# A change to a kernel

A Trainium2 kernel in Tile. Each change is traced through the code before it is run; then its result is given, and at the end why.

## The inputs

From the reference program:

~~~python
D_MODEL = 1024
BATCH = 1
SEQ = 1024
DEPTH = 1
GRID_W = 64
CTX_LEN = 256
CHUNK = 128
Q_BLOCK = 128
EPS = 1e-6
ROPE_THETA = 10000.0
N_MOD = 6
A_HEADS = 4
A_HEAD_DIM = 64
A_WIDTH = A_HEADS * A_HEAD_DIM
ATT_Q_HEADS = 8
ATT_KV_HEADS = 2
ATT_HEAD_DIM = 64
ATT_REP = ATT_Q_HEADS // ATT_KV_HEADS
ATT_WIDTH = ATT_Q_HEADS * ATT_HEAD_DIM
ATT_KV_WIDTH = ATT_KV_HEADS * ATT_HEAD_DIM
ATT_SCALE = ATT_HEAD_DIM ** -0.5
ROPE_AXIS_DIM = ATT_HEAD_DIM // 2
ROPE_AXIS_FREQS = ROPE_AXIS_DIM // 2
C_WIDTH = 256
D_MIX = A_WIDTH + ATT_WIDTH + C_WIDTH
D_FF = 2816
OFF_AU = 0
OFF_AV = OFF_AU + A_WIDTH
OFF_Q = OFF_AV + A_WIDTH
OFF_K = OFF_Q + ATT_WIDTH
OFF_V = OFF_K + ATT_KV_WIDTH
OFF_CB = OFF_V + ATT_KV_WIDTH
OFF_CC = OFF_CB + C_WIDTH
OFF_CH = OFF_CC + C_WIDTH
D_IN = OFF_CH + C_WIDTH
kernel_name = "hybrid_parallel_heads_diffusion_trunk"
_first_inputs = setup_inputs
~~~

The reference program's inputs, by name, type and shape:

~~~text
x: float32 [1, 1024, 1024]
c: float32 [1, 1024]
ctx: float32 [1, 256, 1024]
c_ctx: float32 [1024]
w_mod: float32 [1, 1024, 6144]
b_mod: float32 [1, 6144]
norm1_g: float32 [1, 1024]
w_in: float32 [1, 1024, 2048]
q_norm_g: float32 [1, 64]
k_norm_g: float32 [1, 64]
gmlp_w: float32 [1, 4, 128, 128]
gmlp_b: float32 [1, 4, 128]
conv_c_w: float32 [1, 3, 256]
w_out: float32 [1, 1024, 1024]
norm2_g: float32 [1, 1024]
ffn_up: float32 [1, 1024, 5632]
ffn_conv_w: float32 [1, 3, 5632]
ffn_down: float32 [1, 2816, 1024]
final_g: float32 [1024]
~~~

## The kernel

This version passes the check below. Parts that the changes do not touch are left out, as marked.

~~~python
from contextlib import ExitStack
import concourse.bass as bass
import concourse.tile as tile
from concourse import mybir
from concourse.masks import make_identity
from concourse._compat import with_exitstack
F32 = mybir.dt.float32
F32R = mybir.dt.float32r
AF = mybir.ActivationFunctionType
ALU = mybir.AluOpType
AX = mybir.AxisListType
PSUM = bass.MemoryType.PSUM
P = 128
# ... lines 14 to 25 stand in the diff
QD = 1
NQ = 1
PST = 3
GB0 = 10.3
AC0 = 11.3
WO0 = (11.5, 13, 15, 15.1)
X0 = ("c0 a0 b0 p0 e0 z0 a1 b1 p1 e1 z1", "c1 a2 b2 p2 e2 z2 a3 b3 p3 e3 z3", "")
# ... lines 33 to 49 left out
GF = (0, 1)
# ... lines 51 to 55 left out
MLAG = 8
# ... lines 57 to 67 left out
):
# ... lines 69 to 82 left out
    V, S = Engine("V", nc.vector), Engine("S", nc.scalar)
    G, T = Engine("G", nc.gpsimd), Engine("T", nc.tensor)
    def dma(o, i):
        return tc.keep_in_program_order(nc.sync.dma_start(o, i))
# ... lines 87 to 90 left out
    def pool(name, side=None):
        return tc.tile_pool(name=name, bufs=1, side=side, reuse_waits="tile")
    psb = {}
    def b1(name, n=512):
        pl, tag, bufs = psb["b1"]
        return pl.tile([P, n], F32, name=name, tag=tag, bufs=bufs)
    def b2(name):
        return psb["b2"].tile([P, 1024], F32, name=name, tag="b2", bufs=2)
    psp_ctx = ExitStack()
# ... lines 100 to 110 stand in the diff
    mhalf = const.tile([P, 16], F32, name="mhalf")
    G.memset(mhalf, -0.5)
    def rstd_gen(ss, n, width, pl, name, eng=V):
        v = pl.tile([P, width], F32, name=f"v_{name}", tag="rs_v", bufs=4)
        y = pl.tile([P, width], F32, name=f"y_{name}", tag="rs_y", bufs=4)
        t = pl.tile([P, width], F32, name=f"t_{name}", tag="rs_t", bufs=4)
# ... lines 117 to 134 left out
    at = 16
    small = []
    for nm, ap, n in (
        ("bm", b_mod, 48), ("n1", norm1_g, 8),
        ("n2", norm2_g, 8), ("cw", conv_c_w, 6), ("gb", gmlp_b, 4),
    ):
# ... lines 141 to 151 left out
    scT = const.tile([P, 8, 2], F32, name="scT")
# ... lines 153 to 160 left out
    modB = const.tile([P, KB, 2], F32, name="modB")
    mod2 = const.tile([P, 3, KB], F32, name="mod2")
    A2 = const.tile([P, KB], F32, name="A2")
    ones = const.tile([P, 2], F32, name="ones")
    V.memset(ones, 1.0)
    PASS = ((0, 0), (0, 1), (1, 0))
    def split3(hi, lo, src):
# ... lines 168 to 173 stand in the diff
    def vecs2():
        pv = b1("pv2")
        T.transpose(pv[:, 0:NV - 16], vr[0:NV - 16, :], ident[0:NV - 16, 0:NV - 16])
        V.tensor_copy(vT[:, 16:NV], pv[:, 0:NV - 16])
        bm = rows["bm"]
        V.tensor_scalar(bm1, vT[:, bm + 8:bm + 16], 1.0, None, ALU.add)
    sel = const.tile([4, 2], F32, name="sel")
    V.tensor_tensor(sel, ident[0:4, 0:2], ident[0:4, 2:4], ALU.add)
    def mod_tail(j, half, acc):
        for q in range(4):
            w_ = raw(f"w2_{j}{half}{q}").rearrange("p (k n) -> p k n", k=2)
            c0 = (2 + j) * D + half * 512
            dma(w_, w_mod[q * 256:(q + 1) * 256, c0:c0 + 512]
                .rearrange("(k p) n -> p k n", p=P))
            for kk in range(2):
                k = 2 * q + kk
                if k == 0:
                    G.tensor_scalar(acc, w_[:, kk, :], scT[:, k, 0:1], 1.0,
                                    ALU.mult, ALU.mult)
                else:
                    V.scalar_tensor_tensor(acc, w_[:, kk, :], scT[:, k, 0:1], acc,
# ... lines 195 to 209 stand in the diff
                         start=True, stop=True)
            b0 = rows["bm"] + 16 + 8 * j + 4 * half
            V.tensor_tensor(mod2[:, j, 4 * half:4 * half + 4],
                            pm_[:, 0:8].rearrange("p (q t) -> p q t", t=2)[:, :, 0],
                            vT[:, b0:b0 + 4], ALU.add)
        mlast.append(last)
    mlast = []
    def mod_run(js, acc, lag):
        n, at = 0, []
        for j in js:
            for half in range(2):
                for _ in mod_tail(j, half, acc(f"mac{j}{half}")):
                    n += 1
                    yield
                    if at and n >= at[0] + lag:
                        at.pop(0)
                        mlast.pop(0)()
                at.append(n)
        while mlast:
            n += 1
            yield
            if n >= at[0] + lag:
                at.pop(0)
                mlast.pop(0)()
    def fill(n):
        for _ in range(n):
            next(mfill, None)
    tps = {}
    Qt = [[None, None], [None, None]]
    Kt = [None, None]
    def scores(tb, g):
        hf, i = tb // 4, tb % 4
        pl = []
        st = sm[(2 * tb + g) % 4]
        box = {}
# ... lines 245 to 253 left out
        def lat_mm(h, n):
            if n == 0:
                box["sl"] = tps["pst"].tile([P, NT], F32, name=f"sl{tb}{g}{h}", tag="sl", bufs=2)
            sl = box["sl"]
# ... lines 258 to 263 left out
        def top(h):
            V.tensor_reduce(v(0, h), box["sl"], axis=AX.X, op=ALU.max, negate=True)
            V.tensor_tensor(v(2, h), v(0, h), v(1, h), ALU.min)
            box["sl", h] = box["sl"]
        def soft(h):
            if h == 0:
                if (tb, g) == (0, 0):
                    box["pc"] = raw("pc00").rearrange("p (h n) -> p h n", h=4)
                else:
                    box["pc"] = tps["tp"].tile([P, 4, NC_], F32, name=f"pc{tb}{g}", tag="pc",
# ... lines 274 to 280 stand in the diff
            S.activation(box["pc"][:, h, :], box["sc"][:, h % 2, :], AF.Exp, bias=v(2, h),
                         accum_out=v(4, h))
        def norm(h):
            V.tensor_tensor(v(5, h), v(3, h), v(4, h), ALU.add)
            V.reciprocal(v(6, h), v(5, h))
            for t_ in (box["pc"][:, h, :], pl[h + 1]):
                G.tensor_scalar(t_, t_, v(6, h), 1.0, ALU.mult, ALU.mult)
        ops = {"c": ctx_mm, "a": lambda h: lat_mm(h, 0), "b": lambda h: lat_mm(h, 1),
               "p": top, "e": soft, "z": norm}
        def item(t):
            for o in t.split():
                ops[o[0]](int(o[1]))
# ... lines 293 to 302 stand in the diff
            return wk.tile([P, 2, 256], F32R, name=name, tag="ws", bufs=12)
        def w1k(name, n=256, dt=F32, tag="w1k", bufs=6):
# ... lines 305 to 311 stand in the diff
            return [t_[:, j, :] for j in range(2)]
        def norm_x(*a):
            for _ in norm_gen(*a):
                pass
        def norm_gen(tiles, at, nm, sq, sc):
            n = len(tiles)
            jnk = {e: wk.tile([P, 1024], mybir.dt.bfloat16, name=f"jnk{nm}{e}", tag="ws", bufs=12)
                   for e in sorted(set(sq))}
            for i, t_ in enumerate(tiles):
                acc = ss1[:, at + i:at + i + 1]
# ... lines 322 to 324 left out
                    V.scalar_tensor_tensor(jnk["V"], t_, 1.0, t_, ALU.mult, ALU.mult,
                                           accum_out=acc)
            yield
            rg = rstd_gen(ss1[:, at:at + n], D, n, wk, f"x{nm}")
# ... lines 329 to 331 left out
            for i, t_ in enumerate(tiles):
                if sc[i] == "S":
                    S.activation(t_, t_, AF.Copy, scale=r[:, i:i + 1])
# ... lines 335 to 342 stand in the diff
        tmph = {}
        def x_tr(nm, tiles, kb):
            pt = b1(f"pt{nm}{kb}")
            for i, t_ in enumerate(tiles):
                T.transpose(pt[:, i * P:(i + 1) * P], t_[:, kb * P:(kb + 1) * P], ident)
# ... lines 348 to 354 stand in the diff
            if on_pool == "G":
                G.tensor_scalar(hi, tmp, 1.0, 1.0, ALU.mult, ALU.mult)
            elif on_pool == "V":
                V.tensor_copy(hi, tmp)
            else:
                S.copy(hi, tmp)
            sub_lo(lo, tmp, hi)
# ... lines 362 to 383 left out
        c4 = wk.tile([P, KB, 4], F32R, name="c4")
        S.copy(c4[:, :, 0:2], scT)
# ... lines 386 to 392 stand in the diff
                    .rearrange("(k p) n -> p k n", p=P))
            wraw[kb] = wt
        whl = {}
        def gsplit(kb, j):
# ... lines 397 to 403 stand in the diff
        def gemv(kb):
            if kb in GF:
                pm = b1(f"pm{kb}")
                pj = pm[0:2, 0:256].rearrange("p (j n) -> p j n", j=2)
                for k in range(KB):
                    T.matmul(pj, scT[:, k, :], wraw[kb][:, :, k, :],
                             start=k == 0, stop=k == KB - 1)
# ... lines 411 to 418 left out
        def mod_kb(kb, pm):
            n, sl = (2, ident[0:2, 0:2]) if kb in GF else (4, sel)
# ... lines 421 to 425 left out
            V.tensor_scalar(modB[:, kb, :], pm[:, 256:258], vec("bm", kb), None, ALU.add)
# ... lines 427 to 454 left out
        def kk(kb):
# ... lines 456 to 479 left out
        for t in range(2, KB + 2):
# ... lines 481 to 496 left out
            if t == WKV:
                w_kv, wrest = w_group(1024, w_raw)
                for k in range(t - 1):
                    kk(k)
            if t > WKV:
                if t == WKV + 1:
                    wrest()
                kk(t - 2)
# ... lines 505 to 511 stand in the diff
        dma(gqk[:, 1, :], k_norm_g.partition_broadcast(P))
        V.tensor_scalar(gqk[:, 0, :], gqk[:, 0, :], 0.125, None, ALU.mult)
# ... lines 514 to 520 stand in the diff
                                gqk[:, i, :].unsqueeze(1).broadcast_to([P, 8, 64]), ALU.mult)
                for a in range(2):
# ... lines 523 to 525 left out
                    G.tensor_tensor(hv(rt[:, i, 1]), hv(csn[:, 1]),
                                    gs.unsqueeze(1).broadcast_to([P, 8, 2, 16]), ALU.mult)
# ... lines 528 to 569 left out
        def kv_post(pre, nm, tb, kdst):
# ... lines 571 to 576 left out
            def tail():
                pk = b1(f"pk{nm}")
                for g in range(2):
                    T.transpose(pk[:, g * P:(g + 1) * P], kd[:, g * P:(g + 1) * P], ident)
# ... lines 581 to 583 left out
            pend.append(tail)
        def k_lat(tb):
# ... lines 586 to 604 stand in the diff
            if kb < KB:
                px = x_tr("b", xt[1], kb)
                h_evac("b", px, 512, kb, 0, hsl(1, kb, 0), hsl(1, kb, 1), HI1[kb])
            elif kb - KB < CX:
                c_x(kb - KB)
# ... lines 610 to 615 left out
        for kb in range(CX, 2):
            c_x(kb)
        kv_post(*chains.pop(0))
        for tb in range(4, 8):
# ... lines 620 to 623 left out
        for kb in range(2, KB + 2):
# ... lines 625 to 634 left out
        for tb in range(2):
            pre = kv_pre(pts[tb], f"c{tb}", VC[:, tb])
            chains.append((pre, f"c{tb}", None, k_ctx(tb)))
        def d_part(pt, w, j, hf, kbs):
            for kb in kbs:
                for a, b in PASS:
# ... lines 641 to 647 stand in the diff
            pts = [b1(f"p{nm}{j}{hf}") for j, hf in QUAD[:2]]
            for kbs in (range(4), range(4, KB)):
# ... lines 650 to 657 left out
        def t_run(nm, w, n):
            pts = [b1(f"p{nm}{tb}", 256) for tb in range(n)]
            for kbs in (range(4), range(4, KB)):
# ... lines 661 to 664 left out
                        yield pts[tb]
            for tb in range(n, 8):
# ... lines 667 to 673 stand in the diff
                nxt()
            S.copy(ch[:, j, hf * 512:(hf + 1) * 512], pt)
            if chains:
                kv_post(*chains.pop(0))
# ... lines 678 to 680 left out
        def q_group(g, nxt, nxt_col):
            res, mids = None, []
# ... lines 683 to 689 stand in the diff
                hg = head_rope(*pre, 4, 0, f"q{g}{tb}", tb)
                q3, rb = next(hg)
# ... lines 692 to 708 left out
                pend.append(q_tail)
                if tb == 5:
                    res = w_group(nxt_col)
            if mids:
# ... lines 713 to 719 stand in the diff
            flush(2 - i if i < 2 else 0)
            sl = ch[:, j, hf * 512:(hf + 1) * 512]
            V.tensor_tensor(sl, sl, pt, ALU.mult)
            fill(FILL)
            if hf == 1:
                z, y = ch[:, j, :], cmT[:, j, :]
                V.tensor_scalar(y, z, vec("cw", 2 + j), None, ALU.mult)
                V.scalar_tensor_tensor(y[:, 1:], z[:, :-1], vec("cw", j), y[:, 1:],
                                       ALU.mult, ALU.add)
                V.scalar_tensor_tensor(y[:, :-1], z[:, 1:], vec("cw", 4 + j), y[:, :-1],
                                       ALU.mult, ALU.add)
# ... lines 731 to 739 stand in the diff
            S.activation(vv, pt, AF.Gelu_apprx_tanh)
            v3 = vv.rearrange("p (h d) -> p h d", h=4)
            mu = wk.tile([P, 4], F32, name=f"mu{tb}", tag="ssq", bufs=6)
            V.tensor_reduce(mu, v3, axis=AX.X, op=ALU.add)
            V.tensor_scalar(mu, mu, -1.0 / 64, None, ALU.mult)
            V.tensor_tensor(v3, v3, mu.unsqueeze(2).broadcast_to([P, 4, 64]), ALU.add)
# ... lines 746 to 756 left out
        for tb, pt in enumerate(t_run("av", w_av, NAV)):
# ... lines 758 to 766 left out
        while lns:
            for g_ in list(lns):
                if next(g_, 1):
# ... lines 770 to 776 stand in the diff
                w_cb, nxt = w_group(1280)
            if tb == 7:
                nxt()
            if tb == 3:
                gwT = [ws(f"gwT{l}").rearrange("p a n -> p (a n)") for l in range(2)]
                pg = b1("pg")
# ... lines 783 to 785 left out
        for h in range(4):
            pt = b1(f"pgm{h}")
            for i, (a, b) in enumerate(PASS):
                T.matmul(pt, gwT[a][:, h * P:(h + 1) * P],
                         (vh, vl)[b][:, h].rearrange("p c d -> p (c d)"),
                         start=i == 0, stop=i == 2)
# ... lines 792 to 798 stand in the diff
                T.transpose(pt[:, i * P:(i + 1) * P], u[:, hf * 4 + i, j * P:(j + 1) * P], ident)
            S.copy(aT[:, j, hf * 512:(hf + 1) * 512], pt)
        for j, hf in QUAD:
            a_tr(j, hf)
        QUAD[1:3] = QUAD[2:0:-1]
        for i, ((j, hf), pt) in enumerate(zip(QUAD, d_run("cb", w_cb))):
            sl = cmT[:, j, hf * 512:(hf + 1) * 512]
            V.tensor_tensor(sl, sl, pt, ALU.mult)
            if i == 1:
# ... lines 808 to 810 left out
                pst = tps["pst"] = ps_ctx.enter_context(
                    tc.tile_pool(name="pst", bufs=1, space=PSUM, reuse_waits="tile"))
# ... lines 813 to 816 left out
    gbp = ctx.enter_context(tc.tile_pool(name="gbp", bufs=1, side="right", reuse_waits="tile"))
    gB = [gbp.tile([P, 1024], F32, name="gB0", tag="gB0", bufs=1), None]
    def make_gB0():
        for half in range(2):
            pb = b1(f"pgb0{half}")
# ... lines 822 to 827 left out
    def make_acm(hf, tiles):
        for i, src in ((0, aT), (2, cmT)):
            split3(tiles[0][:, i:i + 2, :], tiles[1][:, i:i + 2, :],
                   src[:, :, hf * 512:(hf + 1) * 512])
        acm[hf] = tiles
    wos = []
    def w_out_part(i):
        n2, q = i // 4, i % 4
        r = raw(f"wo{i}").rearrange("p (k n) -> p k n", k=2)
        dma(r, w_out[q * 256:(q + 1) * 256, n2 * 512:(n2 + 1) * 512]
# ... lines 838 to 852 stand in the diff
            box = {}
            def tr_step(kb):
# ... lines 855 to 863 left out
            def av_step(kb):
                if kb == AVF:
                    box["acc"] = pst.tile([P, 512], F32, name=f"acc{tb}{g}", tag="acc", bufs=1)
                acc = box["acc"]
# ... lines 868 to 871 left out
            def fin(_):
                acc = box["acc"]
# ... lines 874 to 887 left out
        for n in range(len(prog), 20 * len(prog)):
            u_, at = n // len(prog), n % len(prog)
# ... lines 890 to 902 left out
    def psum_main():
        ps_ctx.close()
        psm = ctx.enter_context(tc.tile_pool(name="psm", bufs=1, space=PSUM, reuse_waits="tile"))
        psb["b1"] = (psm, "b1", 8)
    drp = ctx.enter_context(tc.tile_pool(name="drp", bufs=1, space=bass.MemoryType.DRAM))
    xf = ctx.enter_context(pool("xf", "right"))
# ... lines 909 to 931 stand in the diff
    def mixl(kb, l, tb):
        hf, i = tb // 4, tb % 4
        if kb < 2:
            t_ = acm[hf][l][:, kb, :]
        elif kb < 6:
            t_ = att[hf][l][:, kb - 2, :]
        else:
            t_ = acm[hf][l][:, kb - 4, :]
        return t_[:, i * P:(i + 1) * P]
    def o_mm(n2, tb):
        pt = b1(f"po{n2}{tb}")
        for kb in range(KB):
            w_ = wos[4 * n2 + kb // 2]
            for a, b in PASS:
                T.matmul(pt, mixl(kb, a, tb), w_[:, b, kb % 2, :],
                         start=kb == 0 and a == b, stop=kb == KB - 1 and a == 1)
        sl = x1(tb)[:, n2 * 512:(n2 + 1) * 512]
        V.tensor_tensor(sl, sl, pt, ALU.add)
    rs2 = {}
    xs = {}
    def stats2(tb):
# ... lines 953 to 959 stand in the diff
    def h_raw(hf, kb, dst):
        pt = b1(f"p2_{hf}{kb}")
        for i in range(4):
# ... lines 963 to 971 stand in the diff
        else:
            S.copy(hi, src)
        sub_lo(lo, src, hi)
    raw0 = [None, None]
# ... lines 976 to 1012 stand in the diff
            rs.append(r)
        return rs[0][:, 0], rs[1][:, 0], rs[0][:, 1], rs[1][:, 1]
    class Pair:
        def __init__(self, n):
            self.n = n
            self.ps, self.m, self.w = {}, {}, {}
# ... lines 1019 to 1023 left out
        def split(self, k, src):
            t_ = self.w[k] = w4(f"w{k}_{self.n}", [P, 2, 4, P])
            S.copy(t_[:, 0], src)
            sub_lo(t_[:, 1], src, t_[:, 0])
        def load(self):
            if self.a is None:
                self.a = dict(zip(("A11", "A12", "A21", "A22"), up_load(self.n)))
        def prep(self):
            if self.sum:
                return
            self.load()
            a_ = self.a
            self.weights("M1", True)
            s1 = self.sum["M5"] = self.s("S1")
            G.tensor_tensor(s1, a_["A21"], a_["A22"], ALU.add)
            G.tensor_tensor(a_["A21"], a_["A11"], a_["A21"], ALU.subtract)
            G.tensor_tensor(a_["A11"], s1, a_["A11"], ALU.subtract)
            self.sum["M7"], self.sum["M6"] = a_["A21"], a_["A11"]
        def weights(self, k, first=False):
            if k in self.w:
                return
            if not first:
                self.prep()
            if k in self.w:
                return
            a_ = self.a
            if k == "M3":
                self.weights("M2")
                G.tensor_tensor(a_["A12"], a_["A12"], a_["A11"], ALU.subtract)
                self.sum[k] = a_["A12"]
            src = {"M1": "A11", "M2": "A12", "M4": "A22"}.get(k)
            self.split(k, a_[src] if src else self.sum[k])
# ... lines 1056 to 1058 left out
        def mm(self, k, steps=range(4)):
            self.weights(k)
            bk = self.BANK[k]
            if bk not in self.ps:
                self.ps[bk] = b1(f"p{bk}{self.n}")
            first = k in ("M1", "M6", "M5")
            ps, t_ = self.ps[bk], self.w[k]
            for i in steps:
                hm = Hm[self.RHS[k], i // 2]
                for a, b in PASS:
                    T.matmul(ps, t_[:, a, i, :], hm[:, i % 2, b, :],
                             start=first and i == 0 and a == b,
                             stop=i == 3 and a == 1, skip_group_check=not first)
            if 3 in steps:
# ... lines 1073 to 1079 stand in the diff
            S.copy(self.m["1"], self.ps["X"])
# ... lines 1081 to 1098 stand in the diff
            if n % 2:
# ... lines 1100 to 1106 stand in the diff
                V.scalar_tensor_tensor(y_[:, 1:], src[:, :-1], fcw[:, cb:cb + 1], y_[:, 1:],
                                       ALU.mult, ALU.add)
                V.scalar_tensor_tensor(y_[:, :-1], src[:, 1:], fcw[:, 88 + cb:89 + cb],
                                       y_[:, :-1], ALU.mult, ALU.add)
            S.activation(yg, yg, AF.Silu)
# ... lines 1112 to 1118 stand in the diff
            psum_main()
        if tb < PST:
            psb["b1"] = (pst, "sl", 2) if tb % 3 else (pst, "sc", 1)
        o_mm(0, tb)
        if tb >= OF0:
# ... lines 1124 to 1175 stand in the diff
        n, k = seq[at]
        if k == "M2" and n + 1 < NF:
# ... lines 1178 to 1183 stand in the diff
        g = t2(f"g{j}{hf}")
# ... lines 1185 to 1207 stand in the diff
    def d_mm(j, i, n2, tiles):
        if (i, n2) not in po:
            po[i, n2] = b1(f"pd{i}{n2}")
        gt, wt = tiles
        for a, b in PASS:
            T.matmul(po[i, n2], gt[:, a, i * P:(i + 1) * P], wt[:, b, n2 * 512:(n2 + 1) * 512],
# ... lines 1214 to 1224 stand in the diff
        r = rstd_from(ssf, D, 1, xf, f"fin{tb}")
        for n2 in range(2):
            cs = slice(n2 * 512, (n2 + 1) * 512)
            V.scalar_tensor_tensor(x1(tb)[:, cs], x1(tb)[:, cs], r, fg[:, cs],
                                   ALU.mult, ALU.mult)
            dma(out[tb * P:(tb + 1) * P, cs], x1(tb)[:, cs])
    ss7 = xf.tile([P, 3], F32, name="ss7")
    def final_half(n2, cs):
        sl = x1(7)[:, cs]
# ... lines 1234 to 1245 left out
    BOTH = [(i, n2) for i in range(4) for n2 in range(2)]
    last = []
    for j in range(NF):
        ts = early[j] if j < len(early) else d_load0(j)
        if j < 2 or j >= NF - 4:
            last.append(ts)
# ... lines 1252 to 1259 stand in the diff
                        d_mm(k, i, n2, last[k])
                last.clear()
        elif j < NF - 4:
            for i, n2 in BOTH:
                d_mm(j, i, n2, ts)
# ... lines 1265 to 1271 stand in the diff
        for k, ts in enumerate(last):
            d_mm(NF - 4 + k, i, n2, ts)
        evac(i, n2)
    late = []
    for j in range(NF):
        if j < NF - LATE:
# ... lines 1278 to 1284 stand in the diff
            final(j)
        if j < NF - LATE:
            for i, n2 in BOTH:
                d_mm(j, i, n2, ts)
        else:
            late.append(ts)
# ... lines 1291 to 1294 left out
        for n2 in range(2):
# ... lines 1296 to 1322 left out
def kernel(**inputs):
# ... lines 1324 to 1332 left out
    for name, a in data:
        arrays[f"in_{name}"] = a
        args.append(nc.dram_tensor(f"in_{name}", a.shape, mybir.dt.from_np(a.dtype),
                                   kind="ExternalInput").ap())
    args.append(nc.dram_tensor("out_x", (NT, D), F32, kind="ExternalOutput").ap())
# ... lines 1338 to 1341 left out
~~~

## The check

Each version is built for the chip and then run in the instruction-level simulator with its race detector on. The run must end, and the outputs must be finite and agree with the reference within bounds. A version can fail by a data race, a semaphore race, a deadlock, NaN or inf, wrong values, a read of memory that it has not written, or a refusal by the build. The simulator fills memory that was never written with NaN and refuses most reads of bytes that still belong to an earlier tile. Tile gives a tile its slot at its first write; tiles of one tag take their slots in the order in which the code first writes them, while other ready work may be reordered; a deadlock over slots is found when the kernel is built.

## Change 1, to the kernel above

~~~diff
--- before.py
+++ after.py
@@ -14,12 +14,13 @@
 D = 1024
 NT = 1024
 NC_ = 256
-NB8 = 18
 NT2 = 7
 NW4 = 7
-NWR = 3
+NWR = 6
 AHEAD = 3
 LATE = 6
+GW0 = 4
+RAMP = "M1_0 M1_1 H0 C0 H1 M1_2 M2_0 C1 S0 P2 H2 C2 S1 H3 M2_1 C3 M2_2 S2 S3"
 KB = 8
 DFF = 2816
 NF = DFF // P
@@ -100,11 +101,11 @@
     psb["b1"] = (psp_ctx.enter_context(tc.tile_pool(name="psp", bufs=1, space=PSUM)), "b1", 8)
     const = ctx.enter_context(tc.tile_pool(name="const", bufs=1))
     wrp = ctx.enter_context(tc.tile_pool(name="wrp", bufs=1))
-    big = ctx.enter_context(tc.tile_pool(name="big", bufs=1))
+    mxp = ctx.enter_context(tc.tile_pool(name="mxp", bufs=1))
     def raw(name):
         return wrp.tile([P, 1024], F32, name=name, tag="wr", bufs=NWR)
-    def b8(name, shape, dt=F32R):
-        return big.tile(shape, dt, name=name, tag="b8", bufs=NB8)
+    def mx(name, shape, dt=F32R):
+        return mxp.tile(shape, dt, name=name, tag="mx", bufs=8)
     ident = const.tile([P, P], F32, name="ident")
     make_identity(nc, ident)
     sm = [const.tile([P, 32], F32, name=f"sm{i}") for i in range(4)]
@@ -168,6 +169,8 @@
         S.copy(hi, src)
         sub_lo(lo, src, hi)
     kvq = ctx.enter_context(tc.tile_pool(name="kvq", bufs=1))
+    def kq(name, shape, dt=F32R):
+        return kvq.tile(shape, dt, name=name, tag="kq", bufs=7)
     KC = kvq.tile([P, 2, 2, NC_], F32R, name="KC", tag="kc", bufs=1)
     VC = kvq.tile([P, 2, 2, P], F32R, name="VC")
     bm1 = const.tile([P, KB], F32, name="bm1")
@@ -195,15 +198,6 @@
                                            ALU.mult, ALU.add)
             yield
         def last():
-            if j == 3:
-                pb = b1(f"pgb1{half}")
-                T.matmul(pb, ones[:, 0:1].broadcast_to([P, P]), acc, start=True, stop=True)
-                sl = t2(f"g2_{half}")
-                dma(sl, b_mod[40 + 4 * half:44 + 4 * half, :].rearrange("a n -> (a n)")
-                    .partition_broadcast(P))
-                V.tensor_tensor(sl, sl, pb, ALU.add)
-                dma(g2d[:, half * 512:(half + 1) * 512], sl)
-                return
             pm_ = b1(f"pm2_{j}{half}")
             for q in range(4):
                 T.matmul(pm_[:, 2 * q:2 * q + 2], acc[:, q * P:(q + 1) * P], ones,
@@ -274,7 +268,7 @@
                                                bufs=2)
                 pl.append(box["pc"])
             if h % 2 == 0:
-                box["pp"] = pp_tile(f"pp{tb}{g}{h}", h)
+                box["pp"] = hp.tile([P, 2, NT], F32, name=f"pp{tb}{g}{h}", tag="h0", bufs=4)
             p_ = box["pp"][:, h % 2, :]
             pl.append(p_)
             S.activation(p_, box.pop(("sl", h)), AF.Exp, bias=v(2, h), accum_out=v(3, h))
@@ -293,10 +287,6 @@
         return item, pl
     h_ctx = ExitStack()
     hp = h_ctx.enter_context(tc.tile_pool(name="hp", bufs=1))
-    def pp_tile(name, h):
-        if h:
-            return b8(name, [P, 2, NT], F32)
-        return hp.tile([P, 2, NT], F32, name=name, tag="h0", bufs=2)
     with ExitStack() as p_ctx:
         wk = p_ctx.enter_context(tc.tile_pool(name="wk", bufs=1))
         def ws(name):
@@ -305,7 +295,7 @@
             return wk.tile([P, n], dt, name=name, tag=tag, bufs=bufs)
         ss1 = wk.tile([P, 10], F32, name="ss1")
         def load_x(name, src, i):
-            t_ = b8(f"{name}{i}", [P, 2, 1024], F32)
+            t_ = kq(f"{name}{i}", [P, 2, 1024], F32)
             for j in range(2):
                 r0 = (2 * i + j) * P
                 dma(t_[:, j, :], src[r0:r0 + P, :])
@@ -335,8 +325,7 @@
                 else:
                     (V if sc[i] == "V" else G).tensor_scalar(t_, t_, r[:, i:i + 1], 1.0, ALU.mult,
                                                              ALU.mult)
-        hT = [[hp.tile([P, 4, 512], F32R, name=f"hT0_{i}", tag="h0", bufs=2) if i < 2 else
-               b8(f"hT0_{i}", [P, 4, 512]) for i in range(4)],
+        hT = [[hp.tile([P, 4, 512], F32R, name=f"hT0_{i}", tag="h0", bufs=4) for i in range(4)],
               [None] * 4]
         def hsl(half, kb, lo):
             return hT[half][2 * lo + kb // 4][:, kb % 4, :]
@@ -348,7 +337,7 @@
             return pt
         def h_evac(nm, pt, n, kb, who, hi, lo, on_pool):
             if kb % 4 == 0:
-                tmph[nm] = b8(f"tmp{nm}{kb}", [P, 4, 512], F32)
+                tmph[nm] = mx(f"tmp{nm}{kb}", [P, 4, 512], F32)
             tmp = tmph[nm][:, kb % 4, 0:n]
             S.activation(tmp, pt[:, 0:n], AF.Identity,
                          bias=modB[:, kb, who:who + 1], scale=modA[:, kb, who:who + 1])
@@ -386,7 +375,7 @@
         sub_lo(c4[:, :, 2:4], scT, c4[:, :, 0:2])
         wraw = {}
         def gemv_load(kb):
-            wt = b8(f"wm_{kb}", [P, 2, KB, P], F32)
+            wt = kq(f"wm_{kb}", [P, 2, KB, P], F32)
             for j in range(2):
                 w_ = wt[:, j]
                 dma(w_, w_mod[:, j * D + kb * P:j * D + (kb + 1) * P]
@@ -397,7 +386,7 @@
             if kb >= KB or kb in GF:
                 return
             if j == 0:
-                whl[kb] = [b8(f"wm{l}_{kb}", [P, KB, 2 * P]) for l in range(2)]
+                whl[kb] = [mx(f"wm{l}_{kb}", [P, KB, 2 * P]) for l in range(2)]
             hl = whl[kb]
             split3(hl[0][:, :, j * P:(j + 1) * P], hl[1][:, :, j * P:(j + 1) * P],
                    wraw[kb][:, j])
@@ -505,7 +494,7 @@
         order(ORD[2])
         load_b()
         xc = load_x("xc", cx, 0)
-        csg = b8("csn", [P, 2048], F32)
+        csg = mx("csn", [P, 2048], F32)
         csn = csg[:, 0:1024].rearrange("p (a b d) -> p a b d", a=2, b=8)
         gqk = csg[:, 1024:1152].rearrange("p (a d) -> p a d", a=2)
         dma(gqk[:, 0, :], q_norm_g.partition_broadcast(P))
@@ -514,7 +503,7 @@
         dma(csn[:, 0], cos_t.rearrange("(b p) d -> p b d", p=P))
         dma(csn[:, 1], sin_t.rearrange("(b p) d -> p b d", p=P))
         norm_b()
-        rt = b8("rt", [P, 2, 2, 8, 64], F32)
+        rt = mx("rt", [P, 2, 2, 8, 64], F32)
         def rope_tables():
             for i in range(2):
                 G.tensor_tensor(rt[:, i, 0], csn[:, 0],
@@ -586,19 +575,19 @@
             return lambda g: (Kt[g][:, 0, tb * P:(tb + 1) * P], Kt[g][:, 1, tb * P:(tb + 1) * P])
         def k_ctx(tb):
             return lambda g: (KC[:, g, 0, tb * P:(tb + 1) * P], KC[:, g, 1, tb * P:(tb + 1) * P])
-        Vt = b8("V", [P, 8, 2, P])
+        Vt = kq("V", [P, 8, 2, P])
         chains = []
         for tb in range(4):
             pre = kv_pre(pts[tb], f"l{tb}", Vt[:, tb])
             chains.append((pre, f"l{tb}", tb, k_lat(tb)))
         for i in range(4):
-            hT[1][i] = b8(f"hT1_{i}", [P, 4, 512])
+            hT[1][i] = mx(f"hT1_{i}", [P, 4, 512])
         pts = [b1(f"pkl{tb}", 256) for tb in range(4, 8)]
         hC = []
         def c_x(kb):
             if not hC:
-                Kt[:] = [b8(f"K{g}", [P, 2, 1024]) for g in range(2)]
-                hC.extend(b8(f"hC{i}", [P, KB, NC_]) for i in range(2))
+                Kt[:] = [kq(f"K{g}", [P, 2, 1024]) for g in range(2)]
+                hC.extend(kq(f"hC{i}", [P, KB, NC_]) for i in range(2))
             px = x_tr("c", xc, kb)
             h_evac("c", px, NC_, kb, 1, hC[0][:, kb, :], hC[1][:, kb, :], HI2[kb])
         for kb in range(KB + 2):
@@ -641,7 +630,7 @@
                     T.matmul(pt, w(kb, a)[:, j * P:(j + 1) * P], hsl(hf, kb, b),
                              start=kb == 0 and a == b, stop=kb == KB - 1 and a == 1)
         order("")
-        macc = b8("macc", [P, 4, 512], F32)
+        macc = mx("macc", [P, 4, 512], F32)
         mfill = mod_run((0,), lambda nm: macc[:, int(nm[-1]), :], 2)
         QUAD = [(j, hf) for j in range(2) for hf in range(2)]
         def d_run(nm, w):
@@ -667,7 +656,7 @@
                 pt = b1(f"p{nm}{tb}", 256)
                 tok_mm(pt, lhs_tok(tb), w)
                 yield pt
-        ch = b8("ch", [P, 2, 1024], F32)
+        ch = mx("ch", [P, 2, 1024], F32)
         w_q = [None, None]
         for i, ((j, hf), pt) in enumerate(zip(QUAD, d_run("ch", w_ch))):
             if i == 3:
@@ -683,7 +672,7 @@
             for tb, pt in enumerate(t_run(f"q{g}", w_q[g], NQ)):
                 hf, i = tb // 4, tb % 4
                 if i == 0:
-                    Qt[hf][g] = b8(f"Q{hf}{g}", [P, 4, 512])
+                    Qt[hf][g] = kq(f"Q{hf}{g}", [P, 4, 512])
                 if tb == 7:
                     res[1]()
                 pre = head_pre(pt, 4, f"q{g}{tb}")
@@ -713,7 +702,7 @@
                 mids.pop()()
             return res
         w_cc, nxt = q_group(0, nxt, 1536)
-        cmT = b8("cmT", [P, 2, 1024], F32)
+        cmT = mx("cmT", [P, 2, 1024], F32)
         for i, ((j, hf), pt) in enumerate(zip(QUAD, d_run("cc", w_cc))):
             if i == 3:
                 nxt()
@@ -731,9 +720,9 @@
             if i == 2:
                 w_q[1], nxt = w_group(768)
         w_av, nxt = q_group(1, nxt, 256)
-        vw = b8("vw", [P, 8, 256], F32)
-        vh = b8("vh", [P, 4, 8, 64])
-        vl = b8("vl", [P, 4, 8, 64])
+        vw = mx("vw", [P, 8, 256], F32)
+        vh = mx("vh", [P, 4, 8, 64])
+        vl = mx("vl", [P, 4, 8, 64])
         lns = []
         def ln(tb, pt):
             vv = vw[:, tb, :]
@@ -770,7 +759,7 @@
                     lns.remove(g_)
         gw = raw("gw").rearrange("p (k n) -> p k n", k=8)[:, 0:4, :]
         dma(gw, gmlp_w.rearrange("h p q -> p h q"))
-        u = b8("u", [P, 8, 256], F32)
+        u = mx("u", [P, 8, 256], F32)
         for tb, pt in enumerate(t_run("au", w_au, NAU)):
             S.activation(u[:, tb, :], pt, AF.Gelu_apprx_tanh)
             if tb == 5:
@@ -792,7 +781,7 @@
             uv = u[:, :, h * 64:(h + 1) * 64]
             V.scalar_tensor_tensor(uv, pt.rearrange("p (c d) -> p c d", c=8), vec("gb", h),
                                    uv, ALU.add, ALU.mult)
-        aT = b8("aT", [P, 2, 1024], F32)
+        aT = mx("aT", [P, 2, 1024], F32)
         def a_tr(j, hf):
             pt = b1(f"pa{j}{hf}")
             for i in range(4):
@@ -838,15 +827,15 @@
             .rearrange("(k p) n -> p k n", p=P))
         for kk in range(2):
             G.tensor_tensor(r[:, kk, :], r[:, kk, :], gB[0][:, n2 * 512:(n2 + 1) * 512], ALU.mult)
-        t_ = b8(f"wos{i}", [P, 2, 2, 512])
+        t_ = kq(f"wos{i}", [P, 2, 2, 512])
         split3(t_[:, 0], t_[:, 1], r)
         wos.append(t_)
     with t_ctx:
         t_ctx.push(h_ctx)
         tp = tps["tp"] = t_ctx.enter_context(pool("tp"))
-        att = [[b8(f"att{hf}{l}", [P, 4, 512]) for l in range(2)] for hf in range(2)]
+        att = [[mx(f"att{hf}{l}", [P, 4, 512]) for l in range(2)] for hf in range(2)]
         EV = [(GB0, make_gB0),
-              (AC0, lambda: make_acm(0, [b8(f"acm0{l}", [P, 4, 512]) for l in range(2)]))]
+              (AC0, lambda: make_acm(0, [mx(f"acm0{l}", [P, 4, 512]) for l in range(2)]))]
         EV += [(w, lambda: w_out_part(len(wos))) for w in WO0]
         def av(tb, g, pl):
             hf, i = tb // 4, tb % 4
@@ -909,23 +898,24 @@
     fx = ctx.enter_context(pool("fx"))
     ss2 = xf.tile([P, 8], F32, name="ss2")
     fcw = xf.tile([P, 132], F32, name="fcw")
+    def ex(name, shape, dt=F32R):
+        return fx.tile(shape, dt, name=name, tag="ex", bufs=3)
     def t2(name, shape=(P, 512), dt=F32):
         return fx.tile(list(shape), dt, name=name, tag="t2", bufs=NT2)
-    def wx(name):
-        return fx.tile([P, 1024], F32, name=name, tag="wx", bufs=3)
     def w4(name, shape, dt=F32R):
         return fx.tile(shape, dt, name=name, tag="w4", bufs=NW4)
     x1t = [None] * 4
     def x1(tb):
-        return x1t[tb // 2][:, tb % 2, :]
+        t_ = x1t[tb // 2]
+        return t_[tb % 2] if isinstance(t_, list) else t_[:, tb % 2, :]
     x1d = [drp.tile([P, 1024], F32, name=f"x1d{tb}") for tb in range(8)]
-    g2d = drp.tile([P, 1024], F32, name="g2d")
     gud = [drp.tile([P, 1024], F32, name=f"gud{j}") for j in range(NF)]
-    make_acm(1, [b8(f"acm1{l}", [P, 4, 512]) for l in range(2)])
+    make_acm(1, [mx(f"acm1{l}", [P, 4, 512]) for l in range(2)])
     def load_x1(tb):
         if tb < 8:
             if tb % 2 == 0:
-                x1t[tb // 2] = b8(f"x1_{tb}", [P, 2, 1024], F32)
+                x1t[tb // 2] = (ex(f"x1_{tb}", [P, 2, 1024], F32) if tb < 6 else
+                                [w4(f"x1_{t_}", [P, 1024], F32) for t_ in (6, 7)])
             dma(x1(tb), x[tb * P:(tb + 1) * P, :])
     load_x1(0)
     load_x1(1)
@@ -953,7 +943,6 @@
         jk = t2(f"jk{tb}", (P, 1024), mybir.dt.bfloat16)
         S.activation(jk, x1(tb), AF.Square, accum_out=ss2[:, tb:tb + 1])
         rs2[tb] = rstd_from(ss2[:, tb:tb + 1], D, 1, xf, f"n2_{tb}")
-        dma(x1d[tb], x1(tb))
     def norm2(tb, xh):
         V.tensor_scalar(xh, x1(tb), rs2[tb], None, ALU.mult)
         xs[tb] = xh
@@ -963,9 +952,11 @@
             T.transpose(pt[:, i * P:(i + 1) * P], xs[4 * hf + i][:, kb * P:(kb + 1) * P], ident)
         S.activation(dst, pt, AF.Identity, bias=mod2[:, 1, kb:kb + 1], scale=A2[:, kb:kb + 1])
     Hm = {}
+    HPOOL = {"B11": (mx, mx), "B21": (mx, mx), "B22": (mx, kq), "T1": (mx, kq), "T2": (mx, ex),
+             "T3": (mx, kq), "T4": (kq, kq)}
     def h_split(m, i, src, on):
         if i % 2 == 0:
-            Hm[m, i // 2] = b8(f"H{m}_{i}", [P, 2, 2, 512])
+            Hm[m, i // 2] = HPOOL[m][i // 2](f"H{m}_{i}", [P, 2, 2, 512])
         hi, lo = [Hm[m, i // 2][:, i % 2, l, :] for l in range(2)]
         if on == "G":
             G.tensor_scalar(hi, src, 1.0, 1.0, ALU.mult, ALU.mult)
@@ -976,37 +967,36 @@
     def h_first(kb):
         i, s_ = kb // 2, kb % 2
         if kb % 4 == 0:
-            raw0[i // 2] = b8(f"raw0_{i}", [P, 2, 2, 512], F32)
+            raw0[i // 2] = ex(f"raw0_{i}", [P, 2, 2, 512], F32)
         dst = raw0[i // 2][:, i % 2, s_, :]
         h_raw(0, kb, dst)
         h_split(("B11", "B21")[s_], i, dst, "G")
     ht = {}
     def h_second(i):
         if i % 2 == 0:
-            t_ = b8(f"ht{i}", [P, 4, 512], F32)
-            ht[i] = [t_[:, q, :] for q in range(4)]
+            ht[i] = [t2(f"ht{i}{q}") for q in range(3)]
         else:
             t_ = [kvq.tile([P, 2, 512], F32, name=f"hta{i}", tag="kc", bufs=1),
                   gbp.tile([P, 2, 512], F32, name=f"htb{i}", tag="gB0", bufs=1)]
-            ht[i] = [t_[q // 2][:, q % 2, :] for q in range(4)]
+            ht[i] = [t_[q // 2][:, q % 2, :] for q in range(3)]
         for s_ in range(2):
             h_raw(1, 2 * i + s_, ht[i][s_])
     def h_comb(i):
         b11, b21 = [raw0[i // 2][:, i % 2, s_, :] for s_ in range(2)]
-        b12, (c1, c3) = ht[i][0:2], ht[i][2:4]
+        b12, c1 = ht[i][0:2], ht[i][2]
         h_split("B22", i, b12[1], "S")
         V.tensor_tensor(c1, b12[0], b11, ALU.subtract)
         h_split("T1", i, c1, "S")
         V.tensor_tensor(c1, b12[1], c1, ALU.subtract)
         h_split("T2", i, c1, "S")
-        G.tensor_tensor(c3, b12[1], b12[0], ALU.subtract)
-        h_split("T3", i, c3, "G")
+        G.tensor_tensor(b12[0], b12[1], b12[0], ALU.subtract)
+        h_split("T3", i, b12[0], "G")
         G.tensor_tensor(c1, b21, c1, ALU.subtract)
         h_split("T4", i, c1, "S")
     def up_load(n):
         rs = []
         for s_ in range(2):
-            r = (raw(f"wu{n}_0") if s_ == 0 else wx(f"wu{n}_1")).rearrange("p (c i n) -> p c i n", c=2, n=P)
+            r = raw(f"wu{n}_{s_}").rearrange("p (c i n) -> p c i n", c=2, n=P)
             for c_, cb in enumerate((n, NF + n)):
                 dma(r[:, c_], ffn_up[:, cb * P:(cb + 1) * P]
                     .rearrange("(i s p) n -> s p i n", p=P, s=2)[s_])
@@ -1073,7 +1063,7 @@
                 getattr(self, "after_" + k)()
         def uu(self):
             if self.u is None:
-                self.u = b8(f"u{self.n}", [P, 2, 1024], F32)
+                self.u = (kq if self.n % 2 else ex)(f"u{self.n}", [P, 2, 1024], F32)
             return self.u
         def after_M1(self):
             self.m["1"] = t2(f"m1_{self.n}")
@@ -1081,18 +1071,18 @@
         def after_M2(self):
             S.copy(self.uu()[:, 0, 0:512], self.ps["X"])
         def after_M6(self):
-            self.m["u2"] = t2(f"u2_{self.n}")
-            V.tensor_tensor(self.m["u2"], self.m["1"], self.ps["Y"], ALU.add)
+            V.tensor_tensor(self.uu()[:, 0, 512:1024], self.m["1"], self.ps["Y"], ALU.add)
         def after_M5(self):
             pass
         def after_M7(self):
-            u3 = t2(f"u3_{self.n}")
-            V.tensor_tensor(u3, self.m["1"], self.ps["Y"], ALU.add)
-            V.tensor_tensor(self.uu()[:, 1, 512:1024], u3, self.ps["Z"], ALU.add)
+            c22 = self.uu()[:, 1, 512:1024]
+            V.tensor_tensor(c22, self.m["1"], self.ps["Y"], ALU.add)
+            V.tensor_tensor(c22, c22, self.ps["Z"], ALU.add)
         def after_M4(self):
             V.tensor_tensor(self.uu()[:, 1, 0:512], self.m["1"], self.ps["Y"], ALU.add)
         def after_M3(self):
-            V.tensor_tensor(self.uu()[:, 0, 512:1024], self.m["u2"], self.ps["Z"], ALU.add)
+            c12 = self.uu()[:, 0, 512:1024]
+            V.tensor_tensor(c12, c12, self.ps["Z"], ALU.add)
             self.finish()
         def finish(self):
             n, u_ = self.n, self.u
@@ -1100,7 +1090,7 @@
                 ya = kvq.tile([P, 1024], F32, name=f"ya{n}", tag="kc", bufs=1)
                 yg = gbp.tile([P, 1024], F32, name=f"yg{n}", tag="gB0", bufs=1)
             else:
-                y = b8(f"y{n}", [P, 2, 1024], F32)
+                y = kq(f"y{n}", [P, 2, 1024], F32)
                 ya, yg = y[:, 0, :], y[:, 1, :]
             for cb, y_, src in ((NF + n, yg, u_[:, 1, :]), (n, ya, u_[:, 0, :])):
                 S.activation(y_, src, AF.Copy, scale=fcw[:, 44 + cb:45 + cb])
@@ -1112,7 +1102,11 @@
             G.tensor_tensor(ya, ya, yg, ALU.mult)
             dma(gud[n], ya)
     pr = [Pair(n) for n in range(NF)]
-    mfill = mod_run((1, 2, 3), lambda nm: t2(nm), MLAG)
+    mfill = mod_run((1, 2), lambda nm: t2(nm), MLAG)
+    def pair_begin(n):
+        pr[n].weights("M1", True)
+        pr[n].weights("M2", True)
+        pr[n].prep()
     for tb in range(8):
         load_x1(tb + 2)
         if tb == PST:
@@ -1124,52 +1118,82 @@
             fill(OFILL)
         if tb in WOT:
             w_out_part(len(wos))
-    fcr = wx("fcr").rearrange("p (h n) -> p h n", h=8)[0:66]
+    fcr = w4("fcr", [P, 1024], F32).rearrange("p (h n) -> p h n", h=8)[0:66]
     for hh in range(2):
         dma(fcr[:, hh, :], ffn_conv_w[hh * 66:(hh + 1) * 66, :])
+    for n in range(2):
+        pr[n].load()
     for tb in range(4):
         o_mm(1, tb)
         stats2(tb)
         fill(OFILL)
+        if tb < 2:
+            pair_begin(tb)
+    fill(99)
     V.scalar_tensor_tensor(A2, mod2[:, 2, :], 1.0, vT[:, rows["n2"]:rows["n2"] + 8],
                            ALU.add, ALU.mult)
-    for n in range(2):
-        pr[n].load()
-    for n in range(2):
-        pr[n].weights("M1", True)
-        pr[n].weights("M2", True)
-        pr[n].prep()
-    xh0 = [b8(f"xh0{i}", [P, 2, 1024], F32) for i in range(2)]
+    pr[2].load()
+    pf = b1("pf")
+    for hh in range(2):
+        T.transpose(pf[:, hh * 66:(hh + 1) * 66], fcr[:, hh, :], ident[0:66, 0:66])
+    V.tensor_copy(fcw, pf[:, 0:132])
+    xh0 = [kq(f"xh0{i}", [P, 2, 1024], F32) for i in range(2)]
     for i in range(4):
         norm2(i, xh0[i // 2][:, i % 2, :])
+        dma(x1d[i], x1(i))
     for tb in range(4, 8):
         o_mm(1, tb)
         stats2(tb)
         if tb > 4:
             for kb in range((tb - 5) * 3, min(8, (tb - 4) * 3)):
                 h_first(kb)
-    fill(99)
-    xh1 = [b8(f"xh1{i}", [P, 2, 1024], F32) for i in range(2)]
+    xh1 = [kq(f"xh1{i}", [P, 2, 1024], F32) for i in range(2)]
     for i in range(4):
         norm2(4 + i, xh1[i // 2][:, i % 2, :])
-    for i, (n, k) in enumerate(((0, "M1"), (1, "M1"), (0, "M2"), (1, "M2"))):
-        h_second(i)
-        pr[n].mm(k)
-        h_comb(i)
-    pf = b1("pf")
-    for hh in range(2):
-        T.transpose(pf[:, hh * 66:(hh + 1) * 66], fcr[:, hh, :], ident[0:66, 0:66])
-    V.tensor_copy(fcw, pf[:, 0:132])
-    for i in range(4):
+        dma(x1d[4 + i], x1(4 + i))
+    def m65(i):
         for n in range(2):
             for k in ("M6", "M5"):
                 pr[n].mm(k, range(i, i + 1))
-    seq = [(0, "M7"), (1, "M7"), (2, "M1"), (2, "M6"), (0, "M4"), (0, "M3"), (2, "M5"),
-           (1, "M4"), (1, "M3"), (2, "M2"), (2, "M7")]
+    for k in RAMP.split():
+        if k[0] == "M":
+            n = int(k[3])
+            pr[n].weights(k[:2], n == 2)
+            pr[n].mm(k[:2])
+        else:
+            {"H": h_second, "C": h_comb, "S": m65, "P": pair_begin}[k[0]](int(k[1]))
+    seq = [(0, "M7"), (1, "M7"), (2, "M6"), (0, "M4"), (0, "M3"), (2, "M5"), (1, "M4"),
+           (1, "M3"), (2, "M7")]
     for n in range(3, NF):
         seq += [(n, "M1"), (n, "M6"), (n, "M5"), (n - 1, "M4"), (n - 1, "M3"), (n, "M2"),
                 (n, "M7")]
     seq += [(NF - 1, "M4"), (NF - 1, "M3")]
+    gacc = []
+    gw = []
+    def gate_load(i):
+        half, q = i // 4, i % 4
+        if q == 0:
+            gacc.append(t2(f"gacc{half}"))
+        w_ = w4(f"wg{i}", [P, 1024], F32).rearrange("p (k n) -> p k n", k=2)
+        c0 = 5 * D + half * 512
+        dma(w_, w_mod[q * 256:(q + 1) * 256, c0:c0 + 512].rearrange("(k p) n -> p k n", p=P))
+        gw.append(w_)
+    def gate_mac(i):
+        half, q = i // 4, i % 4
+        for kk in range(2):
+            k = 2 * q + kk
+            if k == 0:
+                V.tensor_scalar(gacc[half], gw[i][:, kk, :], scT[:, k, 0:1], None, ALU.mult)
+            else:
+                V.scalar_tensor_tensor(gacc[half], gw[i][:, kk, :], scT[:, k, 0:1], gacc[half],
+                                       ALU.mult, ALU.add)
+    def gate_end(half):
+        bm = w4(f"gbm{half}", [P, 512], F32)
+        dma(bm, b_mod[40 + 4 * half:44 + 4 * half, :].rearrange("a n -> (a n)")
+            .partition_broadcast(P))
+        pb = b1(f"pgb1{half}")
+        T.matmul(pb, ones[:, 0:1].broadcast_to([P, P]), gacc[half], start=True, stop=True)
+        V.tensor_tensor(gacc[half], bm, pb, ALU.add)
     def up_step(at):
         for n_, k_ in seq[at:at + AHEAD]:
             pr[n_].weights(k_)
@@ -1178,6 +1202,12 @@
             pr[n + 1].prep()
         if k == "M4" and n + 3 < NF:
             pr[n + 3].load()
+        if k == "M4" and 0 <= n - GW0 < 8:
+            gate_load(n - GW0)
+        if k == "M6" and 0 <= n - GW0 - 2 < 8:
+            gate_mac(n - GW0 - 2)
+        if k == "M3" and n - GW0 in (10, 11):
+            gate_end(n - GW0 - 10)
         pr[n].mm(k)
     jo = None
     def d_load(j, hf, gt, wt):
@@ -1185,23 +1215,18 @@
         dma(g, gud[j][:, hf * 512:(hf + 1) * 512])
         S.copy(gt[:, 0, :], g)
         sub_lo(gt[:, 1, :], g, gt[:, 0, :])
-        r = (raw, wx)[j % 2](f"wd{j}{hf}")
+        r = raw(f"wd{j}{hf}")
         dma(r, ffn_down[j * P:(j + 1) * P, :])
-        G.tensor_tensor(r, r, gB[1], ALU.mult)
         S.copy(wt[:, 0, :], r)
         sub_lo(wt[:, 1, :], r, wt[:, 0, :])
         return gt, wt
     def wd_tile(j, hf):
-        return b8(f"wd{j}{hf}", [P, 2, 1024])
+        return mx(f"wd{j}{hf}", [P, 2, 1024])
     def d_load0(j):
         return d_load(j, 0, w4(f"gt{j}0", [P, 2, 512]), wd_tile(j, 0))
     early = []
     for at in range(len(seq) - 2):
         up_step(at)
-        if seq[at] == (NF - 1, "M1"):
-            gl2 = b8("gl2", [P, 2, 1024], F32)
-            gB[1] = gl2[:, 0, :]
-            dma(gB[1], g2d)
         if seq[at] in ((NF - 1, "M1"), (NF - 1, "M6"), (NF - 1, "M5"), (NF - 2, "M4")):
             early.append(d_load0(len(early)))
     po = {}
@@ -1214,11 +1239,13 @@
                      start=j == 0 and a == b, stop=j == NF - 1 and a == 1)
     def x1_load(tb):
         if tb % 2 == 0:
-            x1t[tb // 2] = b8(f"x1r_{tb}", [P, 2, 1024], F32)
+            x1t[tb // 2] = kq(f"x1r_{tb}", [P, 2, 1024], F32)
         dma(x1(tb), x1d[tb])
     def evac(tb, n2):
         sl = x1(tb)[:, n2 * 512:(n2 + 1) * 512]
-        V.tensor_tensor(sl, sl, po.pop((tb % 4, n2)), ALU.add)
+        tm = t2(f"ev{tb}{n2}")
+        V.tensor_tensor(tm, po.pop((tb % 4, n2)), gacc[n2], ALU.mult)
+        (G if tb < 4 else V).tensor_tensor(sl, sl, tm, ALU.add)
     def final(tb):
         ssf = xf.tile([P, 1], F32, name=f"ssf{tb}", tag="ssf", bufs=2)
         S.activation(jo[:, 1, :], x1(tb), AF.Square, accum_out=ssf)
@@ -1252,8 +1279,8 @@
         if j < 2:
             for i, n2 in BOTH[:5]:
                 d_mm(j, i, n2, ts)
-                if j == 0 and (i, n2) in ((0, 1), (1, 1)):
-                    up_step(len(seq) - 2 + i)
+                if j == 0 and (i, n2) in ((1, 0), (2, 0)):
+                    up_step(len(seq) - 3 + i)
             if j == 1:
                 for i, n2 in BOTH[5:]:
                     for k in range(2):
@@ -1265,7 +1292,7 @@
         if j == NF - 8:
             for tb in range(4):
                 x1_load(tb)
-            jo = b8("jo", [P, 2, 1024], F32)
+            jo = kq("jo", [P, 2, 1024], F32)
             fg = jo[:, 0, :]
             dma(fg, final_g.partition_broadcast(P))
     for i, n2 in BOTH:
@@ -1278,7 +1305,7 @@
             gt = w4(f"gt{j}1", [P, 2, 512])
         else:
             if (j - NF + LATE) % 2 == 0:
-                g2 = b8(f"gl{j}", [P, 2, 2, 512])
+                g2 = ex(f"gl{j}", [P, 2, 2, 512])
             gt = g2[:, (j - NF + LATE) % 2]
         ts = d_load(j, 1, gt, wd_tile(j, 1))
         if j < 4:
~~~

### Trace

1. The diff, in its order.
- Constants: `NB8` goes, `NWR` 3→6, `GW0` and `RAMP` are new.
- Pool `big` (tag b8, 18 slots) becomes `mxp` (tag mx, 8 slots) and tag kq (7 slots) in `kvq`; later tag ex (3 slots) in `fx` replaces wx.
- The j == 3 branch of `last` goes; the gate is now built by `gate_load/mac/end` in w4 and t2.
- `pp` tiles and hT0 use tag h0 with 4 slots.
- Attention inputs: x, wm raw, V, K, hC, Q, wos go to kq; tmp, wm hi/lo, csn, rt, hT1, macc, ch, cmT, vw, vh, vl, u, aT, att, acm go to mx.
- x1 goes to ex, with blocks 6 and 7 in w4; x1d writes move to after `norm2`.
- `HPOOL` spreads H; raw0 goes to ex, and `ht` uses three t2 tiles.
- u goes to kq or ex, y to kq; u2 and u3 are now held in u itself.
- Ramp order, `seq`, the late `up_step` indices, and `evac` with the gate product.

2. Gate arithmetic. `c0 = 5 * D + half * 512` equals the old `(2 + j) * D` at j = 3, and bias rows 40 to 47 are the same. `evac` multiplies PSUM by `gacc[n2]` in place of scaling the columns of w_down. The column gate commutes with the contraction, so the value is equal. `gate_load(i)` runs at M4 of n = 4+i, inside iteration 5+i; `gate_mac(i)` runs at M6 of n = 6+i. Trip i = 0: load at (4,M4), mac at (6,M6). Last, i = 7: load at (11,M4), mac at (13,M6). `gate_end(0)` is at (14,M3), after all macs. One w4 slot is held at a time. Pool's add in `evac` reads SBUF only, and the PSUM product is on VectorE, as the Trainium skill's PSUM page requires. Closed.

3. Late steps. `up_step(len(seq) - 3 + i)` at (1,0) and (2,0) gives len−2 and len−1, both pairs lying in `BOTH[:5]`. Each remaining step runs exactly once.

4. t2, 7 slots, in the ramp. If `s("S1")` (definition left out) is t2, then at H0 the live tiles are S1_0, S1_1, m1_0, m1_1 and three ht0: 7. At H2 they are m1_0, m1_1, m1_2, S1_2 and three ht2: 7, because S0 has split S1_0 and S1_1. It fits.

5. w4, 7 slots. Before the ramp: x1_6, x1_7, fcr, 0M1, 0M2, 1M1, 1M2 = 7. fcr is released by the `pf` transposes and x1_6/7 after `norm2`. At P2: four M5/M6 weights plus 1M2 and 2M2 = 6. It fits.

6. ex, 3 slots: x1_0, x1_2, x1_4. raw0 takes the first two after `norm2(0..3)` and the x1d writes; u0 takes x1_4's; HT2_2 at C2 takes raw0_0's, last read at C1; u2 at M2_2 takes raw0_2's, after C3. It fits.

7. kq, 7 slots, late: at C2, xh1 (2), T4 (2), B22, T1, T3 upper halves = 7; u1 follows H3, which ends xh1. In attention: V, K0, K1, four Q = 7, with wos taking freed Q and K slots. The unit numbering and `WOT` are in left-out lines, so that stays undecided.

8. mx in the projections. At `q_group`: hT1 (4), rt, macc, ch, cmT = 8, provided csn has ended. vw, vh, vl then take the slots of rt, ch, macc; the end of macc rests on `FILL`, which is left out. At au: hT1 (4), cmT, vh, vl, u = 8, with vw ended; aT follows the `pgm` matmuls that end vh and vl. Tight, with no excess shown.

9. mx from attention on. `att = [[mx(...) for l in range(2)] for hf in range(2)]` is four tiles, `acm0` two, and `make_acm(1, [mx(f"acm1{l}", [P, 4, 512]) for l in range(2)])` two more. Which tiles still hold slots at the first write of acm10?
- cmT and aT: `make_acm` reads `src[:, :, hf * 512:(hf + 1) * 512]` from both for hf = 1, so neither has ended.
- att00, att01: `mixl` reads `att[hf][l]` for tb 0 to 3, for n2 = 0 and again in `o_mm(1, tb)`.
- att10, att11: written in attention and read by `o_mm` for tb 4 to 7.
- acm00, acm01: read by `mixl` for tb 0 to 3, in both n2 passes.
That is 2+4+2 = 8, all of `bufs=8`. acm10 and acm11 would be the ninth and tenth.

10. Can any of the eight end before acm10 is written? cmT and aT end only with the splits that write acm1. att1x ends after o_mm(1,7), which itself reads acm1. The candidates are att0x and acm0x: their last reader is `o_mm(1,3)`, whose operands do not include acm1. Could the scheduler move `o_mm(1,0..3)` ahead?

11. Test of that escape. `o_mm` begins with `pt = b1(f"po{n2}{tb}")`. In the first loop tb 0 to 2 use the `sl`/`sc` tags of `pst`; at tb == 3 `psum_main()` sets `psb["b1"] = (psm, "b1", 8)`, and nothing changes it later. So po04, po05, po06, po07 and then po10 to po13 share tag b1, and their first writes go in code order. po04's first write is `T.matmul(pt, mixl(0, 0, 4), ...)`, where `mixl` returns `acm[1][0][:, 0, :]`, the tile without a slot. Hence po10 cannot be first written before po04, po04 waits on acm10, acm10 waits on a slot, and the earliest slot waits on o_mm(1,3), behind po10. The cycle closes on every schedule.

12. Does the old layout explain why this did not arise? Tag b8 had 18 slots for all of these: att 4, acm 4, aT, cmT, with the remaining 8 left for wos and x1. The split left mx with 8, the number that H later needs, but ten are needed while acm1 is being built. h0 and kq are different tags and lend no slot to mx.

13. Remaining places. mx for H: B11 and B21 would take att0x and acm0x after o_mm(1,3), and B22, T1, T2, T3 lower halves the rest: 8. The early wd tiles take B11's two, T2's and T1's slots. PSUM at H2: X1, X2, Y0, Z0, Y1, Z1 plus a transient = 7 of 8. raw: three pairs × 2 = 6, and pair 3 loads at (0,M4), after the split for (0,M3) from the `AHEAD` window. None adds a fault.

14. Weighing. The gate, the ramp and most slot counts hold. The count in step 9 exceeds its tag by two, and step 11 shuts the only reordering that could free a slot. It depends on printed lines alone and is met when the slots are assigned, before any value is computed. Forecast: the build finds a deadlock over the slots of tag mx.

Verdict before the run: it deadlocks (chance of passing: 5 in 100).

### Result

The version deadlocked.

~~~text
DeadlockException: Deadlock detected!
Tile acm10_6290 (needed by I-6292, InstTensorCopy from kernel.py::78) is waiting for a slot of tag 'mx' of pool 'mxp' (bufs=8); all of that tag's slots are held by aT_3097, acm00_5190, acm01_5191, att00_3305, att01_3306, att10_3307, att11_3308, cmT_1796.
Tile wos7_6451 (needed by I-6452, InstTensorCopy from kernel.py::78) is waiting for a slot of tag 'kq' of pool 'kvq' (bufs=7); all of that tag's slots are held by wos0_5249, wos1_5529, wos2_5906, wos3_5936, wos4_6331, wos5_6365, wos6_6400.
Tile wu2_1_6832 (needed by I-6833, InstDMACopy from kernel.py::87) is waiting for a slot of tag 'wr' of pool 'wrp' (bufs=6); all of that tag's slots are held by wo7_6447, wu0_0_6622, wu0_1_6625, wu1_0_6628, wu1_1_6631, wu2_0_6829.
Tile wM1_2_7159 (needed by I-7160, InstTensorCopy from kernel.py::78) is waiting for a slot of tag 'w4' of pool 'fx' (bufs=7); all of that tag's slots are held by fcr_6619, wM1_0_6682, wM1_1_6736, wM2_0_6685, wM2_1_6739, x1_6_6454, x1_7_6455.
If the tiles on a line above must be live at the same time, raise bufs= for their tag or give some of them another tag.
  line 1365, in kernel: with tile.TileContext(nc) as tc:
~~~

## Trying a fix

Steps 9 to 11 found this: acm10 waits for 'mx' (bufs=8) while aT, cmT, acm00, acm01 and four att tiles hold it. Grouping acm by source lets one kq tile finish aT, whose slot then takes the cmT part; wos7 on 'kq' (bufs=7) follows from the same block.

~~~diff
--- before.py
+++ after.py
@@ -816,7 +816,6 @@
     acm = [None, None]
     def make_acm(hf, tiles):
-        for i, src in ((0, aT), (2, cmT)):
-            split3(tiles[0][:, i:i + 2, :], tiles[1][:, i:i + 2, :],
-                   src[:, :, hf * 512:(hf + 1) * 512])
+        for t_, src in zip(tiles, (aT, cmT)):
+            split3(t_[:, 0], t_[:, 1], src[:, :, hf * 512:(hf + 1) * 512])
         acm[hf] = tiles
     wos = []
@@ -836,5 +835,5 @@
         att = [[mx(f"att{hf}{l}", [P, 4, 512]) for l in range(2)] for hf in range(2)]
         EV = [(GB0, make_gB0),
-              (AC0, lambda: make_acm(0, [mx(f"acm0{l}", [P, 4, 512]) for l in range(2)]))]
+              (AC0, lambda: make_acm(0, [mx(f"acm0{s_}", [P, 2, 2, 512]) for s_ in range(2)]))]
         EV += [(w, lambda: w_out_part(len(wos))) for w in WO0]
         def av(tb, g, pl):
@@ -911,5 +910,5 @@
     x1d = [drp.tile([P, 1024], F32, name=f"x1d{tb}") for tb in range(8)]
     gud = [drp.tile([P, 1024], F32, name=f"gud{j}") for j in range(NF)]
-    make_acm(1, [mx(f"acm1{l}", [P, 4, 512]) for l in range(2)])
+    make_acm(1, [kq("acm10", [P, 2, 2, 512]), mx("acm11", [P, 2, 2, 512])])
     def load_x1(tb):
         if tb < 8:
@@ -923,9 +922,9 @@
         hf, i = tb // 4, tb % 4
         if kb < 2:
-            t_ = acm[hf][l][:, kb, :]
+            t_ = acm[hf][0][:, l, kb, :]
         elif kb < 6:
             t_ = att[hf][l][:, kb - 2, :]
         else:
-            t_ = acm[hf][l][:, kb - 4, :]
+            t_ = acm[hf][1][:, l, kb - 6, :]
         return t_[:, i * P:(i + 1) * P]
     def o_mm(n2, tb):
~~~

The aT split needs no mx slot, so it ends aT and acm11 can follow. In kq, wos0 to wos5 and acm10 make 7; wos6 and wos7 wait for o_mm(0, 7), which needs neither. Later wos4 to wos7, acm10 and two xh0 tiles make exactly 7. No space is added. The tight kq count, raw slots held by wo6 and wo7, and faults in the ramp that the first one hid remain risks. Chance of passing: 66 in 100.

The patched version passed the check.

The pass confirms that the `mx` cycle is gone and that the `kq` wait was only a follower, since that tag kept its seven slots. The patch cures the fault and keeps the split pools. It adds some waiting: `wos6` now also waits for `o_mm(0, 7)`, and `xh1` has less room. The places of `wos4` to `wos7` rest partly on left-out lines. Regrouping acm0 was not tested alone, and the patched version was not run on a chip.

## Why change 1 failed

The deciding rule is that a tile gets its slot at its first write, and that tiles of one tag are first written in code order. It comes from the stated check; the holders come from the message. Before the change, `NB8 = 18` gave the attention outputs, both halves of acm, their sources and the w_out tiles one shared tag, and that protected these lines.

On a chip. The build stops while the instructions are being ordered, so no program exists and nothing reaches a chip.

The trace in hindsight. Steps 9 to 11 decided it and hold: the count of live tiles against the tag, then the PSUM order that shuts the only escape. The message also bears out the w4 count of step 5 and partly settles the doubt of step 7: the attention tiles had left `kq` to the w_out tiles by then.

Steps 4, 7, 8 and 13 rested partly on left-out lines. The first build stopped before the ramp and the later stages. The patched version ran through them, with one `kq` slot more in use during the output projection, and no second fault showed.

To carry over. When one large tag is split into smaller ones, count for each new tag the tiles live at the first write of every new tile, and check whether the last reader of each holder stands, through its own operands or through another tag's first-write order, behind the tile that waits.
